# A change to a kernel

A Trainium2 kernel in raw Bass. Each change is traced through the code before it is run; then its result is given, and at the end why.

## The inputs

From the reference program:

~~~python
D_MODEL = 1024
BATCH = 1
SEQ = 512
DEPTH = 1
CONV_WIDTH = 512
CONV_KERNEL = 31
N_HEADS = 8
QK_NOPE_DIM = 64
QK_ROPE_DIM = 32
V_HEAD_DIM = 64
Q_LORA_RANK = 384
KV_LORA_RANK = 256
ROPE_THETA = 10000.0
Q_BLOCK = 128
QK_HEAD_DIM = QK_NOPE_DIM + QK_ROPE_DIM
MLA_WIDTH = N_HEADS * V_HEAD_DIM
D_FF = 2816
FFN_KERNEL = 3
N_BRANCHES = 2
NORM_EPS = 1e-6
IN_SPLITS = (2 * CONV_WIDTH, Q_LORA_RANK, KV_LORA_RANK, QK_ROPE_DIM, N_BRANCHES * D_MODEL)
D_IN = 2 * CONV_WIDTH + Q_LORA_RANK + KV_LORA_RANK + QK_ROPE_DIM + N_BRANCHES * D_MODEL
ATT_HEADS = 8
ATT_HEAD_DIM = 128
KV_LATENT = 256
IDX_HEADS = 8
IDX_DIM = 64
TOPK_MAX = 256
ATT_SCALE = ATT_HEAD_DIM ** -0.5
INDEX_SCALE = (IDX_HEADS ** -0.5) * (IDX_DIM ** -0.5)
DN_HEADS = 8
DN_DK = 128
DN_DV = 128
CONV_WIDTH_2 = 4
CHUNK = 64
N_GROUPS = 4
EXPERTS_PER_GROUP = 8
N_EXPERTS = N_GROUPS * EXPERTS_PER_GROUP
EXPERT_TOPK = 2
EXPERT_FF = 512
MOE_BLOCK = 128
LN_EPS = 1e-5
RMS_EPS = 1e-6
N_IN = sum(COL_SIZES)
def setup_inputs(seed=0):
    out = dict(first_inputs(seed))
    for name, value in second_inputs(seed + 1).items():
        if name != "x":
            out[name + "_2"] = value
    return out
def setup_inputs(seed=0):
    import zlib
    import numpy as np
    out = dict(_drawn_inputs(seed))
    spreads = {}
    factors = {'norm1_g': 4.662,
     'conv_dw_b': 3.056,
     'conv_ln_g': 4.217,
     'conv_ln_b': 4.872,
     'b_conv_out': 3.364,
     'q_norm_g': 8.0,
     'kv_norm_g': 8.0,
     'norm2_g': 3.224,
     'ffn_dw_b': 3.06,
     'b_ada_2': 3.941,
     'kv_norm_g_2': 8.0,
     'dn_norm_g_2': 26.552}
    for name, (base, spread) in spreads.items():
        noise = np.random.default_rng([zlib.crc32(name.encode()), seed]).standard_normal(out[name].shape)
        drawn = base * np.exp(spread * noise) if base else spread * noise
        out[name] = jnp.asarray(drawn.astype(out[name].dtype))
    for name, factor in factors.items():
        out[name] = (out[name] * factor).astype(out[name].dtype)
    return out
~~~

## The kernel

This version passes the check below. Parts that the changes do not touch are left out, as marked.

~~~python
from contextlib import ExitStack
import numpy as np
import concourse.bass as bass
from concourse import mybir
ACT = mybir.ActivationFunctionType
ALU = mybir.AluOpType
AX = mybir.AxisListType
F32 = mybir.dt.float32
I32 = mybir.dt.int32
BF16 = mybir.dt.bfloat16
U32 = mybir.dt.uint32
P = 128
S = 512
TT = S // P
D = 1024
DT = D // P
# ... lines 17 to 26 left out
BANKS = 8
# ... lines 28 to 32 left out
SECOND_SUMS = 4
EARLY_MOD = 2
class Plan:
    def __init__(self):
# ... lines 37 to 41 left out
        self.holder = [None] * BANKS
        self.claimed = [0] * BANKS
# ... lines 44 to 46 left out
        self.rotation(range(BANKS))
# ... lines 48 to 58 left out
    def rotation(self, plain, pairs=()):
        self.plain = sorted(plain, key=lambda b: self.claimed[b])
        self.twins = sorted(pairs, key=lambda b: self.claimed[b])
# ... lines 62 to 67 left out
    def pair(self, first, second, blocks, between=lambda: None):
        self.align(CHUNK)
        at = self.weights(blocks[0] + blocks[1])
        bank = self.twins[0]
        self.twins = self.twins[1:] + [bank]
        for j, (name, i, engine) in enumerate((first, second)):
            self.pair_of[name, i] = len(self.pair_at)
            self.job(name, i, engine, shared=(at, CHUNK), bank=bank + j)
            if j == 0:
                between()
        self.pair_at.append(at)
    def job(self, name, i, engine, blocks=None, shared=None, bank=None):
        if bank is None:
            bank = self.plain[0]
            self.plain = self.plain[1:] + [bank]
        self.claim(name, i, bank)
        n = len(self.jobs)
        self.jobs.append((name, i, engine))
        self.number[name, i] = n
        self.count[engine] += 1
        self.emptied[name, i] = (engine, self.count[engine])
        if blocks is not None:
            at, many = self.weights(blocks), len(blocks)
        elif shared is not None:
            at, many = shared
        else:
            return
        self.first[name, i] = at
        for c in range(at // CHUNK, (at + many - 1) // CHUNK + 1):
            self.last_user[c] = n
def column_blocks(weight, rows, cols):
    return [(weight, k, cols) for k in range(rows // P)]
def span(a, n=P):
    return ("cols", a, n)
# ... lines 102 to 108 left out
def plan_first(p):
# ... lines 110 to 112 left out
    for t in range(CT):
        p.job("cgate", t, "act", column_blocks("w_in", D, span(CW + t * P)))
        p.job("cval", t, "dve", column_blocks("w_in", D, span(t * P)))
    for t in range(QR // P):
        p.job("qc", t, "act", column_blocks("w_in", D, span(2 * CW + t * P)))
    for t in range(KVR // P):
        p.job("kvc", t, "act", column_blocks("w_in", D, span(2 * CW + QR + t * P)))
    p.job("ssq", 0, "act")
    p.job("kr", 0, "dve", column_blocks("w_in", D, ("rope", None, kr)))
    p.job("sskv", 0, "act")
    for h in range(H1):
        base = h * (NOPE + ROPE)
        p.job("uq", h, "dve", column_blocks("w_uq", QR, ("rope", base, base + NOPE)))
    for i in range(H1 // 2):
        p.job("uk", i, "act", column_blocks("w_ukv", KVR, ("pair", 2 * i * P, (2 * i + 1) * P)))
# ... lines 128 to 141 left out
    for t in range(DT):
        p.job("g1", t, "act", column_blocks("w_in", D, span(g0 + t * P)))
        p.job("g2", t, "act", column_blocks("w_in", D, span(g0 + D + t * P)))
        p.job("mo", t, "dve", column_blocks("w_mla_out", H1 * VD, span(t * P)))
# ... lines 146 to 149 left out
    for t in range(DT):
        p.job("co", t, "dve", column_blocks("w_conv_out", CW, span(t * P)))
    for t in range(DT):
        p.job("wo", t, "dve", column_blocks("w_out", D, span(t * P)))
    p.job("ss2", 0, "act")
    p.job("fg", 0, "dve", column_blocks("w_ffn_up", D, span(0)))
    p.job("fu", 0, "dve", column_blocks("w_ffn_up", D, span(FF)))
    p.rotation((6, 7), (0, 2, 4))
    for t in range(1, FT):
        p.pair(("fg", t, "dve"), ("fu", t, "dve"),
               [column_blocks("w_ffn_up", D, span(at + t * P)) for at in (0, FF)])
    p.rotation(range(BANKS))
    for t in range(DT):
        p.job("fd", t, "dve", column_blocks("w_ffn_down", FF, span(t * P)))
    p.job("ssf", 0, "act")
def block_array(inputs, block):
# ... lines 166 to 168 left out
    name, k, cols = block
    w = inputs[name]
    w = w.reshape(-1, w.shape[-1])[k * P:(k + 1) * P]
    kind = cols[0]
    if kind == "cols":
        c = w[:, cols[1]:cols[1] + cols[2]]
        out[:, :c.shape[1]] = c
    elif kind == "rope":
        if cols[1] is not None:
            out[:, :NOPE] = w[:, cols[1]:cols[1] + NOPE]
        r, h = cols[2], ROPE // 2
# ... lines 180 to 182 left out
    elif kind == "pair":
        out[:, :64] = w[:, cols[1]:cols[1] + 64]
        out[:, 64:] = w[:, cols[2]:cols[2] + 64]
    elif kind == "head":
        out[:, :w.shape[1]] = w
    elif kind == "small":
        for j, at in enumerate((C_WI, C_A, C_B)):
            out[:, 8 * j:8 * j + 8] = w[:, at:at + 8]
    elif kind == "v":
        for j in range(2):
            h = 2 * cols[1] + j
# ... lines 194 to 225 left out
def vec_array(inputs):
    out = np.zeros((P, NVEC), np.float32)
    def put(name, a):
        at, n = VECS[name]
        out[:, at:at + n] = a
    def flat(name):
        return inputs[name].reshape(inputs[name].shape[-1])
    for name, n in (("norm1_g", 8), ("conv_dw_b", CT), ("conv_ln_g", CT), ("conv_ln_b", CT),
# ... lines 234 to 236 left out
        put(name, columns(flat(name), n))
    put("conv_dw_w", inputs["conv_dw_w"][0].reshape(CK, CT, P).transpose(2, 1, 0).reshape(P, -1))
    put("ffn_dw_w", inputs["ffn_dw_w"][0].reshape(3, 2 * FT, P).transpose(2, 1, 0).reshape(P, -1))
    put("conv_w_2", inputs["conv_w_2"][0].reshape(4, 24, P).transpose(2, 1, 0).reshape(P, -1))
    put("ln_g_2", columns(inputs["ln_g_2"][0, 0], 8))
    put("ln_b_2", columns(inputs["ln_b_2"][0, 0], 8))
    j = np.arange(P) % (ROPE // 2)
    freq = 1.0 / (np.float32(10000.0) ** (np.arange(0, ROPE, 2, dtype=np.float32) / ROPE))
    put("freq", freq.astype(np.float32)[j][:, None])
    row = np.arange(P)
    turn = np.where(row < 96, 0.25, np.where(row < 112, 0.5, 0.0))
    put("phase", (turn * TWO_PI).astype(np.float32)[:, None])
    put("turn", turn.astype(np.float32)[:, None])
    return out
class Core:
    def __init__(self, nc, ctx, plan, args):
# ... lines 253 to 255 left out
        self.ps = ctx.enter_context(nc.psum_tensor("banks", [P, BANKS, 512], F32))
        self.ring = self.sb("ring", [P, 4 * PART * P])
        self.ident = self.sb("ident", [P, P])
        self.ones = self.sb("ones", [P, P])
# ... lines 260 to 266 left out
        rows = nc.dram_tensor("expert_rows", [NB * SLOTS, D], F32, kind="Internal").ap()
# ... lines 268 to 276 left out
    def sem(self, name):
        if name not in self.sems:
            self.sems[name] = self.ctx.enter_context(self.nc.semaphore(name))
        return self.sems[name]
# ... lines 281 to 283 left out
    def view(self, at, *shape):
        n = int(np.prod(shape))
        assert at + n <= ARENA, (at, n)
        v = self.arena[:, at:at + n]
        if len(shape) == 2:
            return v.rearrange("p (a b) -> p a b", a=shape[0])
        if len(shape) == 3:
            return v.rearrange("p (a b c) -> p a b c", a=shape[0], b=shape[1])
        return v
    def bank(self, name, i):
        return self.ps[:, self.plan.banks[name, i], :]
    def reused(self, name, i):
        return self.plan.held[name, i] is not None
    def bank_free(self, name, i):
        return self.put_away(*self.plan.held[name, i])
# ... lines 299 to 315 left out
    def mixed(self, at=None):
        v = self.ring[:, 3 * PART * P:4 * PART * P] if at is None else self.arena[:, at:at + PART * P]
        return v.rearrange("p (j k s) -> p j k s", j=4, k=4)
# ... lines 319 to 323 left out
X_, H_, BIG_ = 0, 4096, 8192
# ... lines 325 to 344 left out
def weight_sums(c, v, n):
    at = c.plan.pair_at[n]
    w11, w12, w21, w22 = (c.weight(at + 4 * j, 4) for j in range(4))
    s1, s2, s4 = (c.summed(n, j) for j in range(3))
    v.wait_ge(*c.landed(at))
    if n >= 2:
        v.wait_ge(c.sem("pair_second"), n - 1)
    v.tensor_tensor(s1, w21, w22, ALU.add)
    v.drain()
    v.tensor_tensor(s2, s1, w11, ALU.subtract)
    v.tensor_tensor(w21, w11, w21, ALU.subtract)
    v.drain()
    v.tensor_tensor(s4, w12, s2, ALU.subtract).then_inc(c.sem("weight_sums"), 1)
def moving_sums(c, v, rows, mixed):
    b11, b12, b21, b22 = (rows[:, 4 * k:4 * k + 4, s * HALF_S:(s + 1) * HALF_S] for k in range(2) for s in range(2))
    t1, t2, t3, t4 = (mixed[:, j] for j in range(4))
# ... lines 361 to 366 left out
class Halves:
    def __init__(self, c, first, second, rows, mixed, sums):
        self.c, self.first, self.second = c, first, second
        self.n = c.plan.pair_of[first]
        self.at = c.plan.pair_at[self.n]
        self.rows, self.mixed, self.sums = rows, mixed, sums
        a, b = c.bank(*first), c.bank(*second)
        self.c11, self.c12 = a[:, 0:HALF_S], a[:, HALF_S:S]
        self.c21, self.c22 = b[:, 0:HALF_S], b[:, HALF_S:S]
# ... lines 376 to 380 left out
def pair_opens(c, pe, h, fresh):
    for name, i in (h.first, h.second):
        if c.reused(name, i):
            pe.wait_ge(*c.bank_free(name, i))
    if fresh:
        half = c.ones[:, :].bitcast(BF16)
# ... lines 387 to 389 left out
    pe.wait_ge(c.sem("weight_sums"), h.n + 1)
    pe.wait_ge(c.sem("moving_sums"), h.sums + 1)
    pair_product(pe, h.c12, c.summed(h.n, 0), h.mixed[:, 0]).then_inc(c.sem("pair_opened"), 1)
def pair_second(c, pe, h):
    pe.wait_ge(c.sem("pair_seeded"), h.n + 1)
    pe.wait_ge(c.sem("moving_sums"), h.sums + 3)
    pair_product(pe, h.c22, c.summed(h.n, 1), h.mixed[:, 1])
    pair_product(pe, h.c11, c.weight(h.at + 4, 4), h.rows[:, 4:8, 0:HALF_S]).then_inc(c.sem("pair_second"), 1)
def pair_third(c, pe, h):
    pe.wait_ge(c.sem("pair_upper"), h.n + 1)
    pair_product(pe, h.c22, c.weight(h.at + 8, 4), h.mixed[:, 2]).then_inc(c.sem("pair_third"), 1)
    pair_product(pe, h.c12, c.summed(h.n, 2), h.rows[:, 4:8, HALF_S:S]).then_inc(c.sem("job_done"), 1)
def pair_closes(c, pe, h):
    pe.wait_ge(c.sem("pair_lower"), h.n + 1)
    pe.wait_ge(c.sem("moving_sums"), h.sums + 4)
    pair_product(pe, h.c21, c.weight(h.at + 12, 4), h.mixed[:, 3]).then_inc(c.sem("job_done"), 1)
def pairs_pe(c, pe, pairs, fresh=3, closed=lambda j: None):
    pair_opens(c, pe, pairs[0], fresh > 0)
    for j, h in enumerate(pairs):
        pair_second(c, pe, h)
        if j:
            pair_closes(c, pe, pairs[j - 1])
            closed(j - 1)
        if j + 1 < len(pairs):
            pair_opens(c, pe, pairs[j + 1], j + 1 < fresh)
        pair_third(c, pe, h)
    pair_closes(c, pe, pairs[-1])
    closed(len(pairs) - 1)
def up_pairs(c):
    return [Halves(c, ("fg", t), ("fu", t), c.view(H_, DT, S), c.mixed(), 0) for t in range(1, FT)]
def pair_seeds(c, a, h):
    a.wait_ge(c.sem("pair_opened"), h.n + 1)
    a.activation(h.c22, h.c11, ACT.Copy)
    a.activation(c.aside(h.n), h.c12, ACT.Copy).then_inc(c.sem("pair_seeded"), 1)
def pair_upper(c, v, h):
    v.wait_ge(c.sem("pair_second"), h.n + 1)
    v.tensor_tensor(h.c12, h.c22, c.aside(h.n), ALU.add).then_inc(c.sem("pair_upper"), 1)
def pair_lower(c, v, h):
    v.wait_ge(c.sem("pair_third"), h.n + 1)
    v.tensor_copy(h.c21, h.c22)
    v.tensor_tensor(h.c22, h.c22, c.aside(h.n), ALU.add).then_inc(c.sem("pair_lower"), 1)
def first_pe(c, pe):
    x, h = c.view(X_, DT, S), c.view(H_, DT, S)
# ... lines 433 to 439 left out
    squares = [0, 0]
    def gemm(name, i, rhs, tiles, ready=None, since=0):
        if c.reused(name, i):
            pe.wait_ge(*c.bank_free(name, i))
        bank, at = c.bank(name, i), c.plan.first[name, i]
# ... lines 445 to 451 left out
    def column_sum(name, k, tiles):
        if k == 0 and c.reused(name, 0):
            pe.wait_ge(*c.bank_free(name, 0))
        squares[0] += 1
        pe.wait_ge(c.sem("squares"), squares[0])
        m = pe.matmul(c.bank(name, 0), c.ones[:, :], sq[:, k % 4, :], start=k == 0, stop=k == tiles - 1)
# ... lines 458 to 481 left out
    for t in range(TT):
        pe.wait_ge(*c.bank_free("v", t))
        bank = c.bank("v", t)
# ... lines 485 to 492 left out
    for i in range(n + 2):
        if i < n:
            hd, t = i // TT, i % TT
            pe.wait_ge(*c.bank_free("sc", i))
# ... lines 497 to 501 left out
        if 1 <= i <= n:
            pe.wait_ge(*c.bank_free("pt", i - 1))
# ... lines 504 to 508 left out
        if i >= 2:
            j = i - 2
            hd = j // TT
            pe.wait_ge(*c.bank_free("pv", j))
# ... lines 513 to 518 left out
    for t in range(TT):
        pe.wait_ge(*c.bank_free("ot", t))
        bank = c.bank("ot", t)
# ... lines 522 to 525 left out
    for t in range(DT):
# ... lines 527 to 530 left out
        if t == MEAN_AT:
            pe.wait_ge(*c.bank_free("cmean", 0))
            bank = c.bank("cmean", 0)
            pe.wait_ge(c.sem("conv"), CT)
            for k in range(CT):
                m = pe.matmul(bank, c.ones[:, :], cv[:, k, :], start=k == 0, stop=k == CT - 1)
# ... lines 537 to 550 left out
    pairs_pe(c, pe, up_pairs(c))
# ... lines 552 to 557 left out
def first_act(c, a):
    x, h = c.view(X_, DT, S), c.view(H_, DT, S)
# ... lines 560 to 567 left out
    def squares(source, tiles, before=lambda k: None, tables=False):
        for k in range(tiles):
# ... lines 570 to 575 left out
            a.activation(sq[:, k % 4, :], source(k), ACT.Square).then_inc(c.sem("squares"), 1)
# ... lines 577 to 579 left out
        bank = c.bank(name, 0)
        a.activation(rstd if out is None else out, bank, ACT.Sqrt, bias=eps, scale=1.0 / width) \
# ... lines 582 to 585 left out
    squares(lambda k: x[:, k, :], DT)
# ... lines 587 to 593 left out
        bank = c.bank("cgate", t)
# ... lines 595 to 597 left out
    for t in range(3):
        a.wait_ge(*c.finished("qc", t))
        bank = c.bank("qc", t)
        a.activation(sq[:, t, :], bank, ACT.Square).then_inc(c.sem("squares"), 1)
# ... lines 602 to 606 left out
        bank = c.bank("kvc", t)
# ... lines 608 to 610 left out
    for t in range(2):
        a.activation(sq[:, t, :], kvc[:, t, :], ACT.Square).then_inc(c.sem("squares"), 1)
# ... lines 613 to 616 left out
        bank = c.bank("uq", i)
# ... lines 618 to 621 left out
        bank = c.bank("uk", i)
# ... lines 623 to 626 left out
        bank = c.bank("v", t)
# ... lines 628 to 650 left out
        bank = c.bank("ot", t)
        a.activation(oT[:, :, t * P:(t + 1) * P], bank.rearrange("p (j q) -> p j q", j=TT), ACT.Copy) \
            .then_inc(c.emptied("act", "ot", t), 1)
    for t in range(DT):
        a.wait_ge(*c.finished("g1", t))
        bank = c.bank("g1", t)
        a.activation(c.view(G1_, DT, S)[:, t, :], bank, ACT.Sigmoid).then_inc(c.emptied("act", "g1", t), 1)
        a.wait_ge(*c.finished("g2", t))
        bank = c.bank("g2", t)
# ... lines 660 to 662 left out
        if t == MEAN_AT:
# ... lines 664 to 666 left out
            squares(lambda k: cv[:, k, :], CT, lambda k: a.wait_ge(c.sem("centred"), k + 1))
# ... lines 668 to 675 left out
    squares(lambda k: x[:, k, :], DT, lambda k: a.wait_ge(*c.put_away("wo", k)), True)
# ... lines 677 to 692 left out
    pair_seeds(c, a, ups[0])
    middle_tap("fg", 0)
    for t in range(1, FT):
        middle_tap("fu", t - 1)
        gate_silu(t - 1)
        if t + 1 < FT:
            pair_seeds(c, a, ups[t])
# ... lines 700 to 702 left out
    squares(lambda k: x[:, k, :], DT, lambda k: a.wait_ge(*c.put_away("fd", k)), True)
    a.wait_ge(c.sem("h2"), 2 * DT)
    root("ssf", D)
def first_dve(c, v):
    x, h = c.view(X_, DT, S), c.view(H_, DT, S)
# ... lines 708 to 753 left out
        bank = c.bank("cval", t)
# ... lines 755 to 784 left out
    bank = c.bank("kr", 0)
# ... lines 786 to 794 left out
        bank = c.bank("uq", i)
# ... lines 796 to 829 left out
        bank = c.bank("mo", t)
# ... lines 831 to 846 left out
        bank = c.bank("co", t)
# ... lines 848 to 854 left out
    for t in range(DT):
        v.wait_ge(*c.finished("wo", t))
        bank = c.bank("wo", t)
# ... lines 858 to 863 left out
        if t >= 6:
            weight_sums(c, v, ups[t - 6].n)
# ... lines 866 to 871 left out
    moving_sums(c, v, h, c.mixed())
# ... lines 873 to 878 left out
        bank = c.bank(name, t)
# ... lines 880 to 896 left out
    for t in range(1, FT):
        pair_upper(c, v, ups[t - 1])
        outer_taps("fu", t - 1)
        gated(t - 1)
        pair_lower(c, v, ups[t - 1])
        outer_taps("fg", t)
        if t + 2 < FT:
            weight_sums(c, v, ups[t + 1].n)
# ... lines 905 to 908 left out
        bank = c.bank("fd", t)
# ... lines 910 to 932 left out
IH, ID = 8, 64
# ... lines 934 to 941 left out
ALPHA = 2.0 ** 0.25
LN_EPS = 1e-5
SET_ASIDE = -1e30
FUTURE = -1e38
TAKEN = -3e38
C_QA = 0
C_CK = C_QA + HA * AD
C_QI = C_CK + CKV
C_KI = C_QI + IH * ID
C_WI = C_KI + ID
C_DN = C_WI + IH
C_A = C_DN + 3 * D
# ... lines 954 to 959 stand in the diff
    return {10: (0, 2), 11: (4, 6), 12: (1, 3), 13: (5, 7)}.get(i, ())
def queries_at(i):
    return {13: (0, 2), 14: (4, 6), 16: (1, 3), 17: (5, 7)}.get(i, ())
MIXERS = {"z": ("act", "w_in_2", C_Z), "ga": ("act", "w_in_2", C_G), "gd": ("act", "w_in_2", C_G + D),
          "ba": ("dve", "w_br_att_2", 0), "bd": ("dve", "w_br_dn_2", 0)}
MIX_PAIRS = [(("z", 2 * i), ("z", 2 * i + 1)) for i in range(DH // 2)] \
    + [(("ga", i), ("gd", i)) for i in range(DT)] \
    + [((n, 2 * i), (n, 2 * i + 1)) for n in ("ba", "bd") for i in range(DT // 2)]
# ... lines 968 to 973 stand in the diff
               "ba": (yT, c.mixed(BA_), h_sums + 4), "bd": (q, c.mixed(), h_sums + 8)}
    return [Halves(c, a, b, *sources[a[0]]) for a, b in MIX_PAIRS]
def turns_x(i):
    return i % 4 == 2 and i < HA * TT
def place(b):
    return b // 2 + 4 * (b % 2)
def plan_second(p):
    w = "w_in_2"
    p.job("ki", 0, "act", column_blocks(w, D, ("pair", C_KI, C_KI)))
    p.job("qi", 0, "act", column_blocks(w, D, span(C_QI)))
    p.job("kb", 0, "dve", shared=(p.first["ki", 0], 2 * DT))
    for t in range(1, 4):
        p.job("qi", t, "act", column_blocks(w, D, span(C_QI + t * P)))
    p.align(8)
    small = p.weights(column_blocks(w, D, ("small",)))
    for t in range(TT):
        p.job("sm", t, "act", shared=(small, 8))
    for t in range(2):
        p.job("ck", t, "act", column_blocks(w, D, span(C_CK + t * P)))
# ... lines 993 to 995 left out
    for h in range(HA):
        p.job("qa", h, "act", column_blocks(w, D, span(C_QA + h * P)))
# ... lines 998 to 1001 left out
        v = p.weights([("w_uv_2", (4 * f + j) * 2 + k, ("head",)) for k in range(2) for j in range(4)])
        for t in range(TT):
            p.job("vh", f * TT + t, "act", shared=(v, 8))
    n = HA * TT
    for i in range(n + 2):
        if i < n:
            p.job("s2", i, "dve")
        if 1 <= i <= n:
            p.job("p2", i - 1, "act")
        if i >= 2:
            p.job("o2", i - 2, "dve")
            if (i - 2) % HA == HA - 1:
                for f in range(2):
# ... lines 1015 to 1023 stand in the diff
        for b in decays_at(i):
            p.job("gb", b, "act")
            p.job("kk", b, "dve")
        for b in queries_at(i):
            p.job("qk", b, "dve")
    def merge_32(pair):
        for b in pair:
            p.job("P0", b, "dve")
        for b in pair:
            p.job("vt", b, "dve")
    def merge_32_done(pair):
        for b in pair:
            p.job("Y0", b, "act")
# ... lines 1037 to 1046 left out
        pair, ahead = (2 * t, 2 * t + 1), (2 * t + 2, 2 * t + 3)
# ... lines 1048 to 1065 left out
    p.rotation((6, 7), (0, 2, 4))
    for j, ((a, i), (b, k)) in enumerate(MIX_PAIRS):
        p.pair((a, i, MIXERS[a][0]), (b, k, MIXERS[b][0]),
               [column_blocks(MIXERS[n][1], D, span(MIXERS[n][2] + t * P)) for n, t in ((a, i), (b, k))])
        for t in turns_o(j):
            p.job("oT", t, "dve")
    p.rotation(range(BANKS))
    p.align(CHUNK)
    wo = p.weights([("w_out_2", k, span(j * P)) for k in range(DT) for j in range(DT)])
# ... lines 1075 to 1093 left out
QE_, ST_, MSK_ = BA_ + 8192, BA_ + 9216, BA_ + 10240
# ... lines 1095 to 1102 left out
AG_, AB_ = H_ + 2 * D, H_ + 3 * D
LN_S, MV_S, ROOT_S, RSTD_S = 0, 48, 56, 60
(WI_S, ARAW_S, G_S, BETA_S, CUM_S, LAST_S, EG_S, ET_S, EL_S, KB_S, NALOG_S, DTB_S, TMP_S, TMP2_S) = \
    (32 * i for i in range(14))
M8_S, NM_S, RSUM_S, RINV_S = 448, 472, 476, 480
SQ_S, SK_S, RK_S, BK_S, BV_S, SO_S = WI_S, ARAW_S, TMP_S, TMP2_S, NALOG_S, DTB_S
SMALL = 578
KB2_S = 576
def squares_view(c, i):
    return c.view((W_ + 1024, W_ + 1536, QE_, QE_ + 512)[i % 4], S)
def decay_view(c, b):
    return c.view(V_ + 512 * place(b), S)
def tokens(small, at):
    return small[:, at:at + 32].rearrange("p (t h) -> p t h", t=TT)
def sums(c, pe, name, tiles, source, counted, squares, used=True):
    pe.wait_ge(*c.bank_free(name[0], name[1]))
    bank = c.bank(name[0], name[1])
    for k in range(tiles):
        squares[0] += 1
        pe.wait_ge(c.sem(counted), squares[0])
        m = pe.matmul(bank, c.ones[:, :], source(k), start=k == 0, stop=k == tiles - 1)
        m.then_inc(c.sem("job_done") if k == tiles - 1 else c.sem("squares2_used"), 1)
def second_pe(c, pe):
    x, h = c.view(X_, DT, S), c.view(H_, DT, S)
# ... lines 1127 to 1131 left out
    done = c.sem("job_done")
    squares = [0]
    def gemm(name, i, rhs, tiles, ready=None):
        if c.reused(name, i):
            pe.wait_ge(*c.bank_free(name, i))
        bank, at = c.bank(name, i), c.plan.first[name, i]
# ... lines 1138 to 1148 left out
    pe.wait_ge(*c.bank_free("kb", 0))
# ... lines 1150 to 1154 left out
    m.then_inc(done, 1)
    for t in range(1, 4):
        gemm("qi", t, lambda k: h[:, k, :], DT, ready="h" if t == 1 else None)
    for t in range(TT):
        pe.wait_ge(*c.bank_free("sm", t))
        bank = c.bank("sm", t)
# ... lines 1161 to 1164 left out
        m.then_inc(done, 1)
    for t in range(2):
        gemm("ck", t, lambda k: h[:, k, :], DT)
    sums(c, pe, ("ssck", 0), 2, lambda k: sq[:, k, :], "squares2", squares)
    pe.wait_ge(*c.put_away("ki", 0))
    for i in range(3 * IH):
        t, hd = 1 + i // IH, i % IH
        r = 64 * (hd % 2)
        pe.wait_ge(*c.bank_free("is", i))
        bank = c.bank("is", i)
        pe.wait_ge(*c.put_away("qi", hd // 2))
        pe.matmul(bank[:, 0:(t + 1) * P], qi[r:r + 64, hd // 2, t * P:(t + 1) * P], ki[r:r + 64, 0:(t + 1) * P],
                  start=True, stop=True).then_inc(done, 1)
# ... lines 1178 to 1182 left out
    for i in range(2 * TT):
        f, t = i // TT, i % TT
        pe.wait_ge(*c.bank_free("vh", i))
        bank = c.bank("vh", i)
# ... lines 1187 to 1190 left out
        m.then_inc(done, 1)
    n = HA * TT
    for i in range(n + 2):
        if i < n:
            t, hd = i // HA, i % HA
            pe.wait_ge(*c.bank_free("s2", i))
# ... lines 1197 to 1199 left out
            pe.matmul(bank[:, 0:(t + 1) * P], qa[:, hd, t * P:(t + 1) * P], kh[:, hd, 0:(t + 1) * P],
                      start=True, stop=True).then_inc(done, 1)
        if 1 <= i <= n:
            j = i - 1
            pe.wait_ge(*c.bank_free("p2", j))
# ... lines 1205 to 1208 left out
            m.then_inc(done, 1)
        if i >= 2:
            j = i - 2
            t, hd = j // HA, j % HA
            pe.wait_ge(*c.bank_free("o2", j))
# ... lines 1214 to 1219 left out
            m.then_inc(done, 1)
            if hd == HA - 1:
                for f in range(2):
                    pe.wait_ge(*c.bank_free("y2", 2 * t + f))
# ... lines 1224 to 1228 left out
                    m.then_inc(done, 1)
        if turns_x(i):
            j = i // 4
            pe.wait_ge(*c.bank_free("xt", j))
# ... lines 1233 to 1238 left out
            m.then_inc(done, 1)
    tri = c.view(MSK_, 9, P)[:, TRI, :]
    g = tokens(c.small, G_S)
# ... lines 1242 to 1244 left out
        return range(4 * (b % 2), 4 * (b % 2) + 4)
    def each(name, b, f):
        pe.wait_ge(*c.bank_free(name, b))
        bank = c.bank(name, b)
        for j, hd in enumerate(heads(b)):
            m = f(bank[:, j * P:(j + 1) * P], j, hd)
        m.then_inc(done, 1)
    def mm(out, lhsT, rhs, start=True, stop=True):
        return pe.matmul(out, lhsT, rhs, start=start, stop=stop)
    def ts(b):
        return slice(b // 2 * P, b // 2 * P + P)
    def pairs(at, b):
# ... lines 1257 to 1283 stand in the diff
            each("kk", b, lambda o, j, hd: mm(o, k_[:, hd, ts(b)], k_[:, hd, ts(b)]))
        for b in queries_at(i):
            pe.wait_ge(c.sem("qkv_silu"), 8 + 4 * (b % 2) + 4)
            each("qk", b, lambda o, j, hd: mm(o, k_[:, hd, ts(b)], q[:, hd, ts(b)]))
    def merge_32(pair):
        for b in pair:
            pe.wait_ge(c.sem("unit"), 2 * TT)
            pe.wait_ge(c.sem("expanded"), b + 1)
            each("P0", b, lambda o, j, hd: mm(o, solved(M_, b)[:, j, :], pairs(Y0_, b)[:, j, :]))
        for b in pair:
            pe.wait_ge(c.sem("qkv_silu"), 16 + 4 * (b % 2) + 4)
            each("vt", b, lambda o, j, hd: pe.transpose(o, v_[:, hd, ts(b)], c.ident[:, :]))
    def merge_32_done(pair):
# ... lines 1297 to 1312 left out
        pair, ahead = (2 * t, 2 * t + 1), (2 * t + 2, 2 * t + 3)
# ... lines 1314 to 1348 left out
    pairs_pe(c, pe, mix_pairs(c, SECOND_SUMS), closed=turn_o)
    pe.wait_ge(*c.put_away("bd", DT - 1))
    htok = c.view(HTOK_, TT, D)
    def out_gemm(i):
        t, f = i // 2, i % 2
        pe.wait_ge(*c.bank_free("wo2", i))
        bank, at = c.bank("wo2", i), c.plan.first["wo2", i]
# ... lines 1356 to 1360 left out
        m.then_inc(done, 1)
    def turn_h3(t):
        for f in range(2):
            pe.wait_ge(*c.bank_free("ht", 2 * t + f))
# ... lines 1365 to 1369 left out
            m.then_inc(done, 1)
    def router(t):
        pe.wait_ge(*c.bank_free("rt", t))
        bank, turned = c.bank("rt", t), h3_turned(c, t)
# ... lines 1374 to 1378 left out
        m.then_inc(done, 1)
# ... lines 1380 to 1391 left out
    pe.wait_ge(*c.bank_free("rank", 0))
# ... lines 1393 to 1395 left out
    for t in range(TT):
        m = pe.matmul(ranks[:, t + 1:, :], c.ones[:, :], sel[:, t:t + 1, :].to_broadcast([P, TT - t, NE]),
                      start=False, stop=t == TT - 1)
    m.then_inc(done, 1)
def h3_turned(c, t):
    return c.view(H_ + t % 2 * D, DT, P)
def second_act(c, a):
    x, h = c.view(X_, DT, S), c.view(H_, DT, S)
# ... lines 1404 to 1408 left out
    sm = c.small
    sem = c.sem
    def put(name, i, out, func=ACT.Copy, cols=512, **kw):
        a.wait_ge(*c.finished(name, i))
        bank = c.bank(name, i)
        a.activation(out, bank[:, 0:cols], func, **kw).then_inc(c.emptied("act", name, i), 1)
# ... lines 1415 to 1419 left out
    for j, (name, out) in enumerate((("ki", ki), ("qi", qi[:, 0, :]))):
        a.wait_ge(c.sem("raw_scaled"), j + 1)
        put(name, 0, out, ACT.Identity, bias=sm[:, KB2_S + j:KB2_S + j + 1])
    for t in range(1, 4):
        put("qi", t, qi[:, t, :])
    for t in range(TT):
        a.wait_ge(*c.finished("sm", t))
        bank = c.bank("sm", t)
        if t == 0:
            a.wait_ge(c.sem("mod_rows"), 16)
        a.activation(tokens(sm, WI_S)[:, t, :], bank[:, 0:8], ACT.Copy, scale=INDEX_SCALE)
        a.activation(tokens(sm, ARAW_S)[:, t, :], bank[:, 8:16], ACT.Copy)
        a.activation(tokens(sm, BETA_S)[:, t, :], bank[:, 16:24], ACT.Sigmoid).then_inc(c.emptied("act", "sm", t), 1)
    for t in range(2):
        a.wait_ge(*c.finished("ck", t))
        bank = c.bank("ck", t)
        a.activation(sq[:, t, :], bank, ACT.Square).then_inc(sem("squares2"), 1)
        a.activation(ck[:, t, :], bank, ACT.Copy).then_inc(c.emptied("act", "ck", t), 1)
    put("ssck", 0, rstd, ACT.Sqrt, bias=c.cons[:, 0:1], scale=1.0 / CKV)
    for i in range(3 * IH):
# ... lines 1440 to 1442 left out
        put("is", i, relu[:, i % 4, 0:w], ACT.Relu, w)
    for i in range(HA):
        put("qa", i, qa[:, i, :])
    tmp, nal = sm[:, TMP_S:TMP_S + 32], sm[:, NALOG_S:NALOG_S + 32]
    a.wait_ge(c.sem("powers"), 1)
    for i in range(HA):
        put("kh", i, kh[:, i, :])
# ... lines 1450 to 1456 left out
    for i in range(2 * TT):
        put("vh", i, vh[:, i % TT, 512 * (i // TT):512 * (i // TT) + 512])
    n = HA * TT
    staged = c.view(QI_, 2, D)
    for i in range(n + 2):
# ... lines 1462 to 1466 left out
        if i and turns_x(i - 1):
# ... lines 1468 to 1470 left out
            put("xt", j, staged[:, j // 2 % 2, j % 2 * 512:j % 2 * 512 + 512], scale=ALPHA)
        if 1 <= i <= n:
# ... lines 1473 to 1476 left out
            put("p2", j, probT[:, j % 2, 0:w], cols=w)
# ... lines 1478 to 1487 left out
    def decay_exps(b):
        upper, lower = c.view(QK_ + 512 * b, S), c.view(A5_ + 512 * (place(b) % 2), S)
        a.wait_ge(c.sem("decays"), place(b) + 1)
        put("gb", b, decay_view(c, b), ACT.Exp)
# ... lines 1492 to 1496 left out
        a.wait_ge(c.sem("unit"), place(b) + 1)
        for r in range(0, P, BLK):
            last = a.activation(out[r:r + BLK, 4 * b:4 * b + 4, :], m[r:r + BLK, :, r:r + BLK], ACT.Copy)
        last.then_inc(sem("compacted"), 1)
    def expand(b):
        a.wait_ge(c.sem("inverse"), 1)
        if b >= 2:
            a.wait_ge(*c.finished("X0", b - 2))
        for at, of in ((Y0_, YC_), (X0_, XC_)):
            out = c.view(at + 512 * (b % 2), 4, P)
            blocks = c.view(of, BLK, 32).rearrange("p s h -> p h s")
            for r in range(0, P, BLK):
# ... lines 1509 to 1515 stand in the diff
        if i == 8:
            for half in range(2):
                a.wait_ge(c.sem(f"x_spilled{half}"), 32)
        if i >= 16:
            a.wait_ge(c.sem("q_decayed"), i - 15)
        a.activation(qkv[:, t, :], bank, ACT.Copy, scale=c.vecs[:, w + 3:w + 4]).then_inc(sem("last_tap"), 1)
        a.wait_ge(*c.put_away("dc", t))
        a.activation(qkv[:, t, :], qkv[:, t, :], ACT.Silu).then_inc(sem("qkv_silu"), 1)
        if i < 16:
            a.drain()
            if i >= 4:
                a.wait_ge(*c.finished("l2", DC_ORDER[i - 4]))
# ... lines 1528 to 1539 stand in the diff
            a.activation(sm[:, ET_S:ET_S + 32], sm[:, ET_S:ET_S + 32], ACT.Exp).then_inc(sem("powers_back"), 1)
        if i == 15:
            a.wait_ge(c.sem("powers"), 3)
            a.activation(sm[:, BV_S:BV_S + 32], sm[:, RK_S:RK_S + 32], ACT.Sqrt).then_inc(sem("powers_back"), 1)
        for b in decays_at(i):
            decay_exps(b)
        for b in decays_at(i - 1):
            compact(b)
        if i in (21, 22):
            expand(i - 21)
    def merge_32_done(pair):
        for b in pair:
            put("Y0", b, pairs(Y1_, b))
    def merge_64(pair):
        for b in pair:
            put("Y1", b, pairs(Y1_, b))
# ... lines 1556 to 1560 left out
        pair, ahead = (2 * t, 2 * t + 1), (2 * t + 2, 2 * t + 3)
# ... lines 1562 to 1586 left out
    mixes = mix_pairs(c, SECOND_SUMS)
    outs = {"z": zt, "ga": c.view(V_, DT, S), "gd": c.view(BA_ + 4096, DT, S)}
    def activated(key):
        name, i = key
        if name in outs:
            put(name, i, outs[name][:, i, :], ACT.Silu if name == "z" else ACT.Sigmoid)
    pair_seeds(c, a, mixes[0])
    a.wait_ge(c.sem("powers"), 4)
    a.activation(sm[:, SO_S:SO_S + 32], sm[:, SO_S:SO_S + 32], ACT.Sqrt).then_inc(sem("powers_back"), 1)
    for j, h in enumerate(mixes):
        if j:
            activated(mixes[j - 1].second)
        if j + 1 < len(mixes):
            pair_seeds(c, a, mixes[j + 1])
# ... lines 1601 to 1606 left out
    def put_h3(i):
        put("ht", i, c.view(H_ + i // 2 % 2 * D + i % 2 * 512, 512))
    root(0)
    for t in range(1, TT):
        if t >= 2:
            put("rt", t - 2, logits[:, t - 2, :], cols=36)
# ... lines 1613 to 1615 left out
    put("rt", TT - 2, logits[:, TT - 2, :], cols=36)
    put_h3(2 * TT - 2)
    put_h3(2 * TT - 1)
    put("rt", TT - 1, logits[:, TT - 1, :], cols=36)
# ... lines 1620 to 1622 left out
def second_dve(c, v):
    x, h = c.view(X_, DT, S), c.view(H_, DT, S)
# ... lines 1625 to 1628 left out
    sm, sem = c.small, c.sem
    v.wait_ge(c.sem("h"), DT)
    moving_sums(c, v, h, c.mixed())
# ... lines 1632 to 1646 left out
    wi = tokens(sm, WI_S)
# ... lines 1648 to 1714 left out
    masks = c.view(MSK_, 9, P)
    rk, bk, bv = sm[:, RK_S:RK_S + 32], sm[:, BK_S:BK_S + 32], sm[:, BV_S:BV_S + 32]
    beta, power_q = sm[:, BETA_S:BETA_S + 32], sm[:, SQ_S:SQ_S + 32]
    cum, last = sm[:, CUM_S:CUM_S + 32], sm[:, LAST_S:LAST_S + 32]
    def per_head(table, b):
        g0 = 4 * (b % 2)
        return tokens(sm, table)[:, b // 2, g0:g0 + 4].unsqueeze(2).to_broadcast([P, 4, P])
# ... lines 1722 to 1731 left out
    def decays(b):
        v.wait_ge(*c.finished("gb", b))
        bank = c.bank("gb", b)
        upper, lower = c.view(QK_ + 512 * b, 4, P), pairs(A5_, place(b))
        v.tensor_tensor(upper, wide(bank), per_head(CUM_S, b), ALU.subtract)
# ... lines 1737 to 1743 left out
        bank = c.bank("kk", b)
# ... lines 1745 to 1751 left out
        bank = c.bank("qk", b)
# ... lines 1753 to 1763 left out
        v.drain()
        for r in range(BLK - 1):
            n, w = BLK - 1 - r, r + 1
            now = product[:, 0:n * w].rearrange("p (a b) -> p a b", a=n)
            rows = inv[:, r + 1:, 0:w]
            v.tensor_tensor(now, lower[:, r, r + 1:].unsqueeze(2).to_broadcast([P, n, w]),
                            inv[:, r, 0:w].unsqueeze(1).to_broadcast([P, n, w]), ALU.mult)
            v.drain()
            v.tensor_tensor(rows, rows, now, ALU.subtract)
            v.drain()
            yield
        v.transpose(c.view(YC_, BLK * BLK), c.view(XW_, BLK * BLK))
        v.transpose(c.view(XC_, BLK, BLK), inv.rearrange("p a b -> p b a")).then_inc(sem("inverse"), 1)
# ... lines 1777 to 1787 stand in the diff
        w = VECS["conv_w_2"][0] + 4 * t
        for s in (1, 2, 3):
            m = v.scalar_tensor_tensor(qkv[:, t, s:S], bank[:, 0:S - s], c.vecs[:, w + 3 - s:w + 4 - s],
                                       qkv[:, t, s:S], ALU.mult, ALU.add)
# ... lines 1792 to 1798 stand in the diff
            v.wait_ge(*c.put_away("l2", DC_ORDER[7]))
            v.tensor_scalar(rk, sm[:, SK_S:SK_S + 32], EPS, None, ALU.add)
            v.drain()
            v.reciprocal(rk, rk).then_inc(sem("powers"), 1)
            v.drain()
            v.tensor_tensor(bk, rk, beta, ALU.mult)
            v.drain()
        if i == 16:
            v.wait_ge(c.sem("powers_back"), 2)
            v.scalar_tensor_tensor(sm[:, KB_S:KB_S + 32], bk, -1.0, sm[:, EG_S:EG_S + 32], ALU.mult, ALU.mult)
            v.wait_ge(c.sem("powers_back"), 3)
            v.tensor_tensor(bv, bv, beta, ALU.mult)
            v.drain()
# ... lines 1812 to 1815 left out
        if i == 20:
            v.wait_ge(*c.put_away("l2", DC_ORDER[15]))
# ... lines 1818 to 1823 left out
    def mask(i):
        return masks[:, i, :].unsqueeze(1).to_broadcast([P, 4, P])
# ... lines 1826 to 1847 left out
    for t in range(TT):
        pair, ahead = (2 * t, 2 * t + 1), (2 * t + 2, 2 * t + 3)
# ... lines 1850 to 1865 left out
        for b in pair if t + 1 < TT else ():
            v.wait_ge(*c.finished("st", b))
            bank = c.bank("st", b)
            if t == 0:
                v.tensor_copy(st[:, 4 * (b % 2):4 * (b % 2) + 4, :], wide(bank)).then_inc(c.emptied("dve", "st", b), 1)
                continue
# ... lines 1872 to 1881 left out
    mixes = mix_pairs(c, SECOND_SUMS)
    weight_sums(c, v, mixes[0].n)
    weight_sums(c, v, mixes[1].n)
    v.wait_ge(*c.put_away("o", 2 * TT - 1))
    v.scalar_tensor_tensor(power, power, 1.0 / P, sm[:, SQ_S:SQ_S + 32], ALU.mult, ALU.add).then_inc(sem("powers"), 1)
# ... lines 1887 to 1910 left out
    for j, p in enumerate(mixes):
        pair_upper(c, v, p)
# ... lines 1913 to 1916 left out
        pair_lower(c, v, p)
        gated(p.first)
        if j + 2 < len(mixes):
            weight_sums(c, v, mixes[j + 2].n)
# ... lines 1921 to 1927 left out
        if j == MIXES_Y:
            v.drain()
            v.wait_ge(c.sem("y_back"), 16)
            moving_sums(c, v, c.view(K_, DT, S), c.mixed(BA_))
        if j == MIXES_O:
            v.drain()
            v.wait_ge(*c.finished("gd", DT - 1))
            moving_sums(c, v, q, c.mixed())
# ... lines 1936 to 1976 left out
def second_pool(c, g):
# ... lines 1978 to 2002 left out
    masks = c.view(MSK_, 9, P)
    g.memset(masks[:, MASK_32:TRI, :], -1.0)
    g.memset(masks[:, TRI:TRI_STRICT + 1, :], 1.0)
# ... lines 2006 to 2008 left out
    for i, b in ((MASK_32, 32), (MASK_64, 64)):
        m = masks[:, i, :].rearrange("p (n h j) -> p n h j", h=2, j=b)
# ... lines 2011 to 2020 left out
        g.affine_select(out=masks[:, i, :], in_=masks[:, i, :], compare_op=ALU.not_equal, fill=1.0, base=0,
                        pattern=[[-1, P]], channel_multiplier=1)
    g.affine_select(out=masks[:, TRI, :], in_=masks[:, TRI, :], compare_op=ALU.is_ge, fill=0.0, base=0,
                    pattern=[[1, P]], channel_multiplier=-1)
    g.affine_select(out=masks[:, TRI_STRICT, :], in_=masks[:, TRI_STRICT, :], compare_op=ALU.is_gt, fill=0.0, base=0,
# ... lines 2026 to 2028 left out
    g.memset(c.cons[:, 2:3], 0.0).then_inc(c.sem("masks"), 1)
# ... lines 2030 to 2115 left out
def route_dve(c, v):
# ... lines 2117 to 2165 left out
    bank = c.bank("rank", 0)
# ... lines 2167 to 2174 left out
    v.tensor_tensor_scan(end, c.ones[:, 0:NE], nb, 0.0, ALU.mult, ALU.add)
# ... lines 2176 to 2274 left out
def expert_place(c, n, part):
# ... lines 2276 to 2279 left out
    return c.view((X_, BA_ + 4096, K_, V_, H_)[i - 4], PART * P)
# ... lines 2281 to 2455 left out
        bank = c.ps[:, T_BANK + side, :].rearrange("p (k e s) -> p k e s", k=4, e=2)
# ... lines 2457 to 2482 left out
def experts_dve(c, v):
# ... lines 2484 to 2501 left out
    for n in range(NE):
# ... lines 2503 to 2511 left out
        elif n:
# ... lines 2513 to 2592 left out
Y0_ROWS, Y1_ROWS, Z_ = K_, H_, V_
# ... lines 2594 to 2640 left out
def constants_pool(c, g):
    g.memset(c.cons[:, 0:1], EPS)
    g.memset(c.view(U_, CT * (S + CK - 1)), 0.0).then_inc(c.sem("pads"), 1)
    g.memset(c.ones[:, :], 1.0).then_inc(c.sem("constants"), 1)
    g.drain()
    g.affine_select(out=c.ident[:, :], in_=c.ones[:, :], compare_op=ALU.is_equal, fill=0.0, base=0,
# ... lines 2647 to 2724 left out
~~~

## The check

Each version is built for the chip and then run in the instruction-level simulator with its race detector on. The run must end, and the outputs must be finite and agree with the reference within bounds. A version can fail by a data race, a semaphore race, a deadlock, NaN or inf, wrong values, a read of memory that it has not written, or a refusal by the build. The simulator fills memory that was never written with NaN and refuses most reads of bytes that still belong to an earlier tile.

## Change 1, to the kernel above

~~~diff
--- before.py
+++ after.py
@@ -954,6 +954,7 @@
 C_B = C_A + DH
 C_Z = C_B + DH
 C_G = C_Z + D
+DC_PAIRS = 5
 DC_ORDER = tuple(range(8, 16)) + tuple(range(8)) + tuple(range(16, 24))
 BLK = 32
 def decays_at(i):
@@ -968,6 +969,9 @@
 SCALES_O, TURNS_O, MIXES_Y, MIXES_O = range(0, 4), range(4, 8), 9, 13
 def turns_o(j):
     return (2 * (j - TURNS_O[0]), 2 * (j - TURNS_O[0]) + 1) if j in TURNS_O else ()
+def dc_pairs(c, h_sums):
+    return [Halves(c, ("dc", DC_ORDER[2 * j]), ("dc", DC_ORDER[2 * j + 1]), c.view(H_, DT, S), c.mixed(), h_sums)
+            for j in range(DC_PAIRS)]
 def mix_pairs(c, h_sums):
     h, yT, q = (c.view(at, DT, S) for at in (H_, K_, Q_))
     sources = {"z": (h, c.mixed(), h_sums), "ga": (h, c.mixed(), h_sums),
@@ -1015,9 +1019,22 @@
                     p.job("y2", (i - 2) // HA * 2 + f, "act")
         if turns_x(i):
             p.job("xt", i // 4, "act")
+    p.rotation((6, 7), (0, 2, 4))
     for i, t in enumerate(DC_ORDER):
-        p.job("dc", t, "dve", column_blocks(w, D, span(C_DN + t * P)))
-        if 2 <= i < 18:
+        if i < 2 * DC_PAIRS:
+            if i % 2 == 0:
+                u = DC_ORDER[i + 1]
+                p.pair(("dc", t, "dve"), ("dc", u, "dve"), [column_blocks(w, D, span(C_DN + n * P)) for n in (t, u)])
+                continue
+        else:
+            if i == 2 * DC_PAIRS:
+                p.rotation(range(BANKS))
+            p.job("dc", t, "dve", column_blocks(w, D, span(C_DN + t * P)))
+        if i % 2 and i < 2 * DC_PAIRS:
+            for n in (i - 3, i - 2):
+                if n >= 0:
+                    p.job("l2", DC_ORDER[n], "act")
+        elif 2 <= i < 18:
             p.job("l2", DC_ORDER[i - 2], "act")
         if i == 3:
             p.job("G", 0, "act")
@@ -1257,27 +1274,38 @@
         return c.view(at + 512 * (b % 2), 4, P)
     def solved(at, b):
         return c.view(at + 512 * b, 4, P)
+    def length(n):
+        u = DC_ORDER[n]
+        pe.wait_ge(*c.bank_free("l2", u))
+        bank = c.bank("l2", u)
+        squares[0] += 1
+        pe.wait_ge(c.sem("squares2"), squares[0])
+        for k in range(TT):
+            m = pe.matmul(bank[:, k:k + 1], squares_view(c, n)[:, k * P:(k + 1) * P], c.ones[:, 0:1],
+                          start=True, stop=True)
+        m.then_inc(done, 1)
+    def decay_sums():
+        pe.wait_ge(c.sem("masks"), 1)
+        pe.wait_ge(*c.bank_free("G", 0))
+        bank = c.bank("G", 0)
+        pe.wait_ge(c.sem("g"), 1)
+        for u in range(TT):
+            pe.matmul(bank[:, 8 * u:8 * u + 8], tri, g[:, u, :], start=True, stop=True)
+            m = pe.matmul(bank[:, 32 + 8 * u:40 + 8 * u], c.ones[:, :], g[:, u, :], start=True, stop=True)
+        m.then_inc(done, 1)
+    def lengths(j):
+        for n in (2 * j - 2, 2 * j - 1):
+            if n >= 0:
+                length(n)
+        if j == 1:
+            decay_sums()
+    pairs_pe(c, pe, dc_pairs(c, SECOND_SUMS), closed=lengths)
     for i, t in enumerate(DC_ORDER):
+        if i < 2 * DC_PAIRS:
+            continue
         gemm("dc", t, lambda k: h[:, k, :], DT)
-        if 2 <= i < 18:
-            u = DC_ORDER[i - 2]
-            pe.wait_ge(*c.bank_free("l2", u))
-            bank = c.bank("l2", u)
-            squares[0] += 1
-            pe.wait_ge(c.sem("squares2"), squares[0])
-            for k in range(TT):
-                m = pe.matmul(bank[:, k:k + 1], squares_view(c, i - 2)[:, k * P:(k + 1) * P], c.ones[:, 0:1],
-                              start=True, stop=True)
-            m.then_inc(done, 1)
-        if i == 3:
-            pe.wait_ge(c.sem("masks"), 1)
-            pe.wait_ge(*c.bank_free("G", 0))
-            bank = c.bank("G", 0)
-            pe.wait_ge(c.sem("g"), 1)
-            for u in range(TT):
-                pe.matmul(bank[:, 8 * u:8 * u + 8], tri, g[:, u, :], start=True, stop=True)
-                m = pe.matmul(bank[:, 32 + 8 * u:40 + 8 * u], c.ones[:, :], g[:, u, :], start=True, stop=True)
-            m.then_inc(done, 1)
+        if i < 18:
+            length(i - 2)
         for b in decays_at(i):
             each("gb", b, lambda o, j, hd: mm(o, g[:, b // 2, hd:hd + 1].to_broadcast([P, P]), tri))
             pe.wait_ge(c.sem("qkv_silu"), 8)
@@ -1509,7 +1537,18 @@
                 last = a.activation(out[r:r + BLK, :, r:r + BLK], blocks[r:r + BLK, 4 * b:4 * b + 4, :], ACT.Copy)
         last.then_inc(sem("expanded"), 1)
     a.wait_ge(*c.put_away("o2", n - 1))
+    opened = dc_pairs(c, SECOND_SUMS)
+    pair_seeds(c, a, opened[0])
+    def dc_length(u):
+        put("l2", u, tokens(sm, SQ_S if u < 8 else SK_S)[:, :, u % 8], cols=TT)
     for i, t in enumerate(DC_ORDER):
+        if i % 2 == 0 and 4 <= i <= 2 * DC_PAIRS:
+            for n in (i - 4, i - 3):
+                dc_length(DC_ORDER[n])
+        if i == 4:
+            put("G", 0, sm[:, CUM_S:CUM_S + 64], cols=64)
+        if i % 2 == 0 and i // 2 + 1 < DC_PAIRS:
+            pair_seeds(c, a, opened[i // 2 + 1])
         a.wait_ge(*c.finished("dc", t))
         bank = c.bank("dc", t)
         w = VECS["conv_w_2"][0] + 4 * t
@@ -1528,12 +1567,9 @@
             if i == 2:
                 a.wait_ge(c.sem("y_spilled"), 16)
             a.activation(squares_view(c, i), qkv[:, t, :], ACT.Square).then_inc(sem("squares2"), 1)
-        if 2 <= i < 18:
-            u = DC_ORDER[i - 2]
-            put("l2", u, tokens(sm, SQ_S if u < 8 else SK_S)[:, :, u % 8], cols=TT)
-        if i == 3:
-            put("G", 0, sm[:, CUM_S:CUM_S + 64], cols=64)
-        if i == 5:
+        if 2 * DC_PAIRS <= i < 18:
+            dc_length(DC_ORDER[i - 2])
+        if i == 6:
             a.wait_ge(c.sem("powers"), 2)
             a.activation(sm[:, EG_S:EG_S + 32], sm[:, CUM_S:CUM_S + 32], ACT.Exp)
             a.activation(sm[:, EL_S:EL_S + 32], sm[:, LAST_S:LAST_S + 32], ACT.Exp)
@@ -1777,11 +1813,17 @@
     v.wait_ge(c.sem("masks"), 1)
     v.wait_ge(*c.finished("xt", 2 * TT - 1))
     steps = block_inverses()
+    weight_sums(c, v, dc_pairs(c, SECOND_SUMS)[0].n)
+    weight_sums(c, v, dc_pairs(c, SECOND_SUMS)[1].n)
+    pair_upper(c, v, dc_pairs(c, SECOND_SUMS)[0])
+    halves = dc_pairs(c, SECOND_SUMS)
     for i, t in enumerate(DC_ORDER):
         for b in decays_at(i - 1)[1:]:
             key_products(b)
         for b in queries_at(i - 1):
             query_products(b)
+        if i % 2 == 0 and i < 2 * DC_PAIRS:
+            pair_lower(c, v, halves[i // 2])
         v.wait_ge(*c.finished("dc", t))
         bank = c.bank("dc", t)
         v.wait_ge(c.sem("last_tap"), i + 1)
@@ -1792,7 +1834,11 @@
             if s < 3:
                 v.drain()
         m.then_inc(c.emptied("dve", "dc", t), 1)
-        if i == 4:
+        if i % 2 == 0 and i // 2 + 2 < DC_PAIRS:
+            weight_sums(c, v, halves[i // 2 + 2].n)
+        if i % 2 == 0 and i // 2 + 1 < DC_PAIRS:
+            pair_upper(c, v, halves[i // 2 + 1])
+        if i == 5:
             v.wait_ge(*c.put_away("G", 0))
             v.tensor_tensor(sm[:, ET_S:ET_S + 32], last, cum, ALU.subtract).then_inc(sem("powers"), 1)
         if i == 10:
~~~

### Trace

1. Hunks in order.
   - `DC_PAIRS = 5`: ten of the 24 dc tiles are paired.
   - `dc_pairs` builds `Halves` over H_, `c.mixed()` and sums base `SECOND_SUMS`.
   - Plan: banks become plain (6,7) and twins (0,2,4). Five `p.pair` calls are made and the l2 jobs regrouped. Full rotation returns at i=10.
   - PE: `length`, `decay_sums` and `lengths` become functions. `pairs_pe` runs with `closed=lengths`, and the gemm loop skips i<10.
   - ACT: `pair_seeds` calls are added, l2 puts are grouped, G is put at i=4, and the exps move from i=5 to i=6.
   - DVE: `weight_sums`, `pair_upper` and `pair_lower` are interleaved, and the G subtraction moves from i=4 to i=5.

2. PE order, unrolled: open0, second0, open1, third0, second1, close0, lengths(0) (empty), open2, third1, second2, close1, lengths(1) = l2 0, l2 1, G, open3, third2, second3, close2, lengths(2) = l2 2,3, open4, third3, second4, close3, lengths(3) = l2 4,5, third4, close4, lengths(4) = l2 6,7. Then i=10: dc, l2 8, and so on.

3. Does `job_done` rise in plan order? The plan gives i=0: dc0, dc1. At i=1, n is -2 and -1, so nothing is added. At i=2: dc2, dc3. At i=3: l2 0, l2 1, G. At i=4: dc4, dc5; at i=5: l2 2,3. At i=8: dc8, dc9; at i=9: l2 6,7. At i=10: dc10, l2 8; at i=17: l2 15. PE posts third0 (dc0), close0 (dc1), third1 (dc2), close1 (dc3), l2 0, l2 1, G, third2 (dc4), close2 (dc5), and so on. The sequences are identical. The even-i `continue` skips the `elif` that would plan an l2 job, besides decays, which begin at 10, and queries, which begin at 13.

4. Do the emptied counts follow the engines? ACT puts l2 0,1 at the head of i=4, then G; 2,3 at i=6; 4,5 at i=8; 6,7 at i=10, since `4 <= i <= 2 * DC_PAIRS` includes 10. Later in i=10 comes `dc_length(DC_ORDER[8])`, and then `decay_exps`. That is plan order, each once, 16 in all. DVE empties dc in i order. No count is out of place.

5. Can banks 6 and 7 lock? l2 0 takes one, l2 1 the other, and G reuses l2 0's. So PE in `decay_sums` waits on ACT's i=4 head. ACT reaches i=4 after dc2 (third1) and dc3 (close1), both before lengths(1). Its i=2 `pair_seeds(opened[2])` needs open2, also earlier. Its Silu waits need DVE to empty dc2 and dc3. DVE's end of i=2 calls `pair_upper(halves[2])`, needing second2, which precedes close1. So ACT reaches i=4, drains l2 0, and G proceeds. l2 4 needs l2 2 put at ACT i=6, reached after close2. l2 6 needs l2 4 put at ACT i=8, where `finished` dc8 is third4, but the puts come first and need only lengths(3). There is no cycle.

6. Pair handshakes, first trip. DVE runs weight_sums 0 and 1, and open0 goes. ACT seeds 0, and second0 goes. DVE does pair_upper(0), open1 needs the second weight sum, and third0 follows. ACT's i=0 seeds 1 after open1, then waits for dc0. DVE i=0 runs pair_lower(0), the taps, weight_sums(2) and pair_upper(1); the last needs second1, which needs seed 1, already issued by ACT ahead of its dc0 wait. close0 needs pair_lower(0). open2 needs weight_sums(2), which follows the dc0 taps; those wait on `last_tap` 1, from ACT after third0. All come earlier.

7. Middle and last trips. ACT i=4 seeds 3, needing open3: weight_sums(3) at DVE i=2, and banks of dc0/dc1, already emptied. At i=6 ACT seeds 4, and open4 follows lengths(2), which needs squares 2 and 3. DVE i=6 adds no weight sum (5 < 5 is false) and does pair_upper(4); i=8 does pair_lower(4). third4 follows lengths(3), whose squares 4 and 5 were issued at ACT i=4 and 5. The chain ends cleanly.

8. Global pair indices. FT is 22, so the first part uses pairs 0 to 20, dc takes 21 to 25, and the mixes start at 26. `weight_sums` for 21 waits `pair_second` 20, already reached. For 23 it waits 22, set by dc pair 0. Mix pair 26 waits 25, dc pair 3. Only PE increments this semaphore, in order. Could weight_sums(j+2) overwrite `summed(n, 2)` while third(j) reads it? `pair_third` rides on the matmul before that read, but `v.wait_ge(*c.finished("dc", t))` stands between and covers it.

9. `aside` reuse: seeds j+2 waits open j+2, which follows close j, which waits pair_lower(j). Even two slots suffice. The placement of `summed` and `aside` is in lines left out, so an alias with attention buffers cannot be excluded.

10. PSUM collisions. The Trainium skill's PSUM page makes any two engines on one bank and quadrant an error, so each overlap matters. ACT's Copy of dc0 in the first bank can meet DVE's pair_lower or PE's close0, both in the second. DVE taps wait `last_tap`. PE close j writes the second bank while the taps read the first. third's last matmul is in the first bank while pair_lower works in the second. All are kept apart.

11. Written bits. `fresh` is 3, so pairs 0 to 2 each prepare one twin. Pairs 3 and 4 return to twins 0 and 1, where no other job runs, and that page says ACT and DVE writes leave the bits alone. The mixes prepare theirs again.

12. Inputs. `moving_sums(c, v, h, c.mixed())` is the opening DVE work of the second part, and z/ga read the same sums later. H_ was already the operand of every dc gemm. So h and mixed are live here, and counts 5 to 8 have been posted or will be.

13. Moved scalar work. G is put at ACT i=4; DVE subtracts at i=5 behind `put_away("G", 0)`. ACT at i=6 waits `powers` 2, which DVE posts without needing dc6. At DVE i=10 `put_away` of l2 7 is set at ACT's i=10 head, ahead of the `last_tap` DVE has already awaited. `squares_view` keeps its four slots: i=10 waits l2 6, issued in lengths(4).

14. Return to eight banks at i=10. Sorting by last claim gives dc4 to dc9, l2 6, l2 7. dc10, l2 8, gb, kk, gb, kk take the first six, all emptied by DVE up to i=9. dc11 takes l2 6's bank, put at ACT i=10. Least-recent order then continues as a round of eight.

15. Weights. Each pair holds 16 blocks, and `weight_sums` waits `landed` before it touches them. Its in-place write of w21 is followed by PE's `weight_sums` wait. The ring refill code is left out. The paired sums are exact algebra with slightly more rounding, the scheme z and ga already use.

16. Forecast: the counts, banks and handshakes all close, so a pass is expected. The riskiest new access is G's bank reuse inside `lengths(1)`, closed by the `dc_length` puts at ACT i=4. The residual risk is a race from unseen placement of `summed` or `aside`, then a hang in the unseen weight loader.

Verdict before the run: it passes the check (chance of passing: 77 in 100).

### Result

The version passed the check. It also gave the right result on a Trainium2 chip.

## Why change 1 passed

A near version deadlocked:

~~~text
DeadlockException: Deadlock detected!
simulate(): machine quiescent with 15 timeline(s) still parked — deadlock:
  Core 0: PE waits for ACT, ACT waits for PE.
  The program has branches, so an instruction said to be still to come may never run.
  Core 0: PE is stuck at I-3329 (EventSemaphore, just before kernel.py:1293): emptied_act (Sem109) is 200 and must be >= 201. 
~~~

From that version to this one:

~~~diff
--- before.py
+++ after.py
@@ -1543,4 +1543,9 @@
         put("l2", u, tokens(sm, SQ_S if u < 8 else SK_S)[:, :, u % 8], cols=TT)
     for i, t in enumerate(DC_ORDER):
+        if i % 2 == 0 and 4 <= i <= 2 * DC_PAIRS:
+            for n in (i - 4, i - 3):
+                dc_length(DC_ORDER[n])
+        if i == 4:
+            put("G", 0, sm[:, CUM_S:CUM_S + 64], cols=64)
         if i % 2 == 0 and i // 2 + 1 < DC_PAIRS:
             pair_seeds(c, a, opened[i // 2 + 1])
@@ -1563,16 +1568,6 @@
                 a.wait_ge(c.sem("y_spilled"), 16)
             a.activation(squares_view(c, i), qkv[:, t, :], ACT.Square).then_inc(sem("squares2"), 1)
-        if i < 2 * DC_PAIRS:
-            if i % 2 == 0:
-                for n in (i - 4, i - 3):
-                    if n >= 0:
-                        dc_length(DC_ORDER[n])
-        elif i == 2 * DC_PAIRS:
-            for n in (i - 4, i - 3, i - 2):
-                dc_length(DC_ORDER[n])
-        elif i < 18:
+        if 2 * DC_PAIRS <= i < 18:
             dc_length(DC_ORDER[i - 2])
-        if i == 4:
-            put("G", 0, sm[:, CUM_S:CUM_S + 64], cols=64)
         if i == 6:
             a.wait_ge(c.sem("powers"), 2)
~~~

The weak point is the two plain banks. `p.rotation((6, 7), (0, 2, 4))` leaves two banks for three jobs of `lengths(1)`: l2 0, l2 1 and G. So G takes l2 0's bank, and `decay_sums` waits `c.bank_free("G", 0)` until ACT has emptied l2 0.

On PE, `lengths(1)` comes after close1 and before open3 and third2. In this version ACT puts l2 0 and l2 1 at the head of i=4, ahead of `pair_seeds(c, a, opened[3])` and of the wait for dc4, which third2 finishes. ACT gets there once dc2 and dc3 are finished and tapped, needing nothing behind `lengths(1)`.

The near version put the lengths at the end of trip 4, after the pair-3 seeds, which need open3, and after dc4's wait. PE stopped with `emptied_act` at 200, needing 201; the site is just before the first matmul of `decay_sums`, whose only wait on `emptied_act` is the one on l2 0's bank. ACT's own wait is not printed; by the code it is `pair_opened` for open3.

The deciding rule comes from the code: each engine runs its own stream in order, so the put that frees a bank must not stand behind work that PE issues after the claim. The message confirms the cycle.

The trace in hindsight. The forecast was right. Step 5 decided it: it found G on l2 0's bank, waiting for the puts at the head of ACT's i=4, and step 16 named that line as the riskiest access. The near version broke exactly there.

Recounted: PE's job order, pairs 21 to 25, the bank chain and the counts all agree.

Step 9 left open where `summed` and `aside` lie, step 12 took the counts 5 to 8 from a partly printed `moving_sums`, and step 15 left the ring refill unseen. The pass, with the race detector on, settles the first two doubts and the loader hang for the simulator run; the right chip result is stated separately.

To carry over. When jobs move onto a smaller bank rotation, list which job frees each reused bank, and check that its put stands in the emptying engine's stream ahead of any wait on work that PE issues after the reuse.
